# A change to a kernel

A Trainium2 kernel in raw Bass. Each change is traced through the code before it is run; then its result is given, and at the end why.

## The inputs

From the reference program:

~~~python
D_MODEL = 1024
BATCH = 1
SEQ = 512
DEPTH = 1
CHUNK = 64
Q_BLOCK = 128
POOL_WIDTH = D_MODEL // 2
POOL_WINDOWS = (2, 4, 8, 16)
N_POOL_GROUPS = len(POOL_WINDOWS)
POOL_GROUP = POOL_WIDTH // N_POOL_GROUPS
SB_HEAD_DIM = 64
SB_HEADS = (D_MODEL // 2) // SB_HEAD_DIM
SB_WIDTH = SB_HEADS * SB_HEAD_DIM
IN_WIDTH = POOL_WIDTH + 3 * SB_WIDTH
N_BRANCHES = 2
D_FF = 4 * D_MODEL
RMS_EPS = 1e-6
DEPTH_2 = 2
N_META = 16
N_A_LAYERS = DEPTH_2 // 2
N_B_LAYERS = DEPTH_2 - N_A_LAYERS
NORM_EPS = 1e-6
GDN_QK_HEADS = 8
GDN_V_HEADS = 16
GDN_DK = 128
GDN_DV = 128
GDN_CONV = 4
GDN_CHUNK = 64
GDN_QK_W = GDN_QK_HEADS * GDN_DK
GDN_V_W = GDN_V_HEADS * GDN_DV
GDN_CONV_W = 2 * GDN_QK_W + GDN_V_W
GDN_IN_W = GDN_CONV_W + GDN_V_W + 2 * GDN_V_HEADS
MLA_HEADS = 16
MLA_NOPE = 128
MLA_ROPE = 64
MLA_V = 128
MLA_Q_RANK = 256
MLA_KV_RANK = 128
MLA_QK = MLA_NOPE + MLA_ROPE
MLA_V_W = MLA_HEADS * MLA_V
MLA_IN_W = MLA_Q_RANK + MLA_V_W
ROPE_THETA = 10000.0
def setup_inputs(seed=0):
    out = dict(first_inputs(seed))
    for name, value in second_inputs(seed + 1).items():
        if name != "x":
            out[name + "_2"] = value
    return out
def setup_inputs(seed=0):
    import zlib
    import numpy as np
    out = dict(_drawn_inputs(seed))
    spreads = {}
    factors = {'pool_scale': 3.732,
     'b_gate': 8.0,
     'g_post_mix': 3.021,
     'g_pre_mlp': 3.278,
     'g_post_mlp': 3.426,
     'pre_norm_2': 2.696,
     'post_norm_2': 3.822,
     'gdn_out_norm_2': 5.064,
     'kv_norm_2': 5.725,
     'kv_latent_norm_2': 5.904,
     'mla_q_latent_norm_2': 8.0}
    for name, (base, spread) in spreads.items():
        noise = np.random.default_rng([zlib.crc32(name.encode()), seed]).standard_normal(out[name].shape)
        drawn = base * np.exp(spread * noise) if base else spread * noise
        out[name] = __import__('jax').numpy.asarray(drawn.astype(out[name].dtype))
    for name, factor in factors.items():
        out[name] = (out[name] * factor).astype(out[name].dtype)
    return out
~~~

## The kernel

This version passes the check below. Parts that the changes do not touch are left out, as marked.

~~~python
import concourse.bass as bass
import numpy as np
from concourse import mybir
from contextlib import ExitStack
F32 = mybir.dt.float32
FR = mybir.dt.float32r
BF16 = mybir.dt.bfloat16
ALU = mybir.AluOpType
ACT = mybir.ActivationFunctionType
AX = mybir.AxisListType
P = 128
D = 1024
KT = D // P
SEQ, META = 512, 16
T = META + SEQ
HALF = T // 2
PW = KT * P
RING = 4
AHEAD = 2
NG = 4
HG = 4
UNITS = tuple((2 * p + a, i) for p in range(2) for a, i in
              ((0, 0), (1, 2), (0, 1), (1, 3), (1, 0), (0, 2), (1, 1), (0, 3)))
CHUNKS = 5
# ... lines 25 to 31 left out
P_FF = P_OUT + 8
P_GDN = P_FF + 64
# ... lines 34 to 75 left out
def two(ap):
    return ap.rearrange("p (a b) -> p a b", a=2)
def build(nc, A, out):
    ctx = ExitStack()
    with ctx:
# ... lines 81 to 86 left out
        X = sb("x_res", KT * T)[:].rearrange("p (k t) -> p k t", k=KT)
# ... lines 88 to 114 left out
        HS = sb("h_split", 2 * KT * T, FR)[:].rearrange("p (h k t) -> p h k t", h=2, k=KT)
        sm_all = sb("sm", 6 * CHUNKS * (16 + HG))
        sm = sm_all[:, 0:6 * CHUNKS * 16].rearrange("p (a c n) -> p a c n", a=6, c=CHUNKS)
# ... lines 118 to 122 left out
        F = sb("work", 9408)
        with nc.sbuf_tensor("y_split", [P, 2 * KT * T], FR) as yt:
            Y = yt[:].rearrange("p (h k t) -> p h k t", h=2, k=KT)
        OV = sb("ov", 2 * KT * T)
# ... lines 127 to 132 left out
        PS = ctx.enter_context(nc.psum_tensor("ps", [P, 8, 512], F32))
        def acc2(b):
            return PS[:, b:b + 2, 0:HALF]
        def norm_scratch(t, base, n):
            v = [t[:, base + i * T:base + i * T + n] for i in range(6)]
            return dict(sq=v[0:2], sum=v[2], rs=v[3], tmp=v[4:6])
        N1 = norm_scratch(F, 6208, SEQ)
# ... lines 140 to 145 stand in the diff
        vt = vtf.rearrange("p (s c) -> p s c", s=4)
        aprob = F[:, 2048 + 8 * SEQ:2048 + 8 * SEQ + 1280]
        ABS, SPF = (ab0, ab1), (sp0, sp1)
        ge = (F[:, 8192:8704], F[:, 8704:9216])
# ... lines 150 to 168 left out
        acc1 = F[:, 0:4096].rearrange("p (k t) -> p k t", k=KT)
# ... lines 170 to 174 left out
        QKV = F[:, KT * T:2 * KT * T].rearrange("p (k t) -> p k t", k=KT)
# ... lines 176 to 209 left out
        QR = F[:, 8384:8384 + 2 * SEQ].rearrange("p (h t) -> p h t", h=2)
        rt = (F[:, 7392:7392 + T], F[:, 7920:7920 + T])
        rk = (F[:, 8448:8448 + T], wba_f[:, 0:T])
        qlat = tuple(v[:, 0:SEQ] for v in NK["tmp"])
        qsq = tuple(v[:, 0:SEQ] for v in NK["sq"])
# ... lines 215 to 223 stand in the diff
              OV[:, 912:1552].rearrange("p (c n) -> p c n", c=CHUNKS))
        rq = (OV[:, 528:1040], OV[:, 1040:1552])
        VT = OV[:, 1552:4112].rearrange("p (c n) -> p c n", c=CHUNKS)
# ... lines 227 to 236 left out
        def sem(name):
            if name not in sems:
                sems[name] = ctx.enter_context(nc.semaphore(name))
            return sems[name]
# ... lines 241 to 243 left out
        used = sem("panel_used")
        def mat(i, n=P):
            return mats[0:n, i, 0:n]
        def col(name, i=0, n=P):
            return cols[0:n, COL[name] + i:COL[name] + i + 1]
        def turn(p, i, length):
            return p if i is None else p + i * length
        def split_high(act, p, i=None, length=0):
            s = p % RING
            rounds = 16 * (p // RING + 1)
            act.wait_ge(landed[s], rounds if i is None else rounds + i * (16 * length // RING))
            if p >= RING:
                act.wait_ge(used, turn(p - RING + 1, i, length))
            act.activation(wsp[:, s, 0, :], raw[:, s, :], ACT.Copy).then_inc(hi_ready, 1)
# ... lines 258 to 266 left out
        def mm3t(pe, b, wh, wl, x, k, start, stop):
            for a in range(2):
                c = slice(a * HALF, (a + 1) * HALF)
                last = mm3(pe, PS[:, b + a, 0:HALF], wh, wl, x[:, 0, k, c], x[:, 1, k, c], start, stop)
            return last
# ... lines 272 to 275 left out
        def tile_512(pe, p, b, x, i=None, length=0, x_ready=None, signal=True):
            pe.wait_ge(lo_ready, turn(p + 1, i, length))
            for kt in range(KT):
                if x_ready is not None:
                    pe.wait_ge(*split_ready(x_ready, kt + 1))
                last = mm3(pe, PS[:, b, :], *panel(p, kt), x[:, 0, kt, META:T], x[:, 1, kt, META:T],
                           kt == 0, kt == KT - 1)
            last.then_inc(used, 1)
        def tile_T(pe, p, b, x, i=None, length=0, x_ready=None):
            pe.wait_ge(lo_ready, turn(p + 1, i, length))
            for kt in range(KT):
                if x_ready is not None:
                    pe.wait_ge(*split_ready(x_ready, kt + 1))
                last = mm3t(pe, b, *panel(p, kt), x, kt, kt == 0, kt == KT - 1)
            last.then_inc(used, 1)
        NORMS = ["n1", "nA", "n2", "nB", "n3", "nC", "n4", "nD"]
        SPLITS = ["n1", "n2", "n3", "n4", "n5"]
        SCALED = ["n1", "n3"]
# ... lines 294 to 299 stand in the diff
                   "norm_sum": (ON_DVE, KT - 2), "norm_mean": (ON_DVE, 1), "norm_branch": (ADDS, KT),
                   "norm_added": (ADDS, len(DVE_ADDS)), "norm_added_pool": (ADDS, len(POOL_ADDS)),
# ... lines 302 to 308 stand in the diff
        def split_ready(tag, k):
            return sem("norm_lo"), nth("norm_lo", tag, k)
        def added(tag, k):
            if k in POOL_ADDS:
                return sem("norm_added_pool"), nth("norm_added_pool", tag, POOL_ADDS.index(k) + 1)
            return sem("norm_added"), nth("norm_added", tag, DVE_ADDS.index(k) + 1)
        def squares_read(tag, k):
            if tag in ON_PE:
                return sem("norm_acc"), nth("norm_acc", tag, k + 1)
            return sem("norm_sum"), nth("norm_sum", tag, max(1, k))
        def norm_square(act, tag, src, N, kt, ready=None):
            if ready is not None:
                act.wait_ge(*ready(kt))
            if kt >= 2:
                act.wait_ge(*squares_read(tag, kt - 2))
            act.activation(N["sq"][kt % 2], src(kt), ACT.Square).then_inc(sem("norm_sq"), 1)
        def norm_squares(act, tag, src, N, ready=None):
            for kt in range(KT):
                norm_square(act, tag, src, N, kt, ready)
        def norm_sum_step(dve, tag, N, kt):
            dve.wait_ge(sem("norm_sq"), nth("norm_sq", tag, kt + 1))
# ... lines 330 to 336 left out
        def norm_mean(pe, tag, N, wide, b=4, m=MEAN_D):
            if tag in ON_PE:
                for kt in range(KT):
                    pe.wait_ge(sem("norm_sq"), nth("norm_sq", tag, kt + 1))
                    for a in range(2 if wide else 1):
                        w = HALF if wide else SEQ
                        last = pe.matmul(PS[:, b + a, 0:w], mat(m), N["sq"][kt % 2][:, a * w:(a + 1) * w],
                                         start=kt == 0, stop=kt == KT - 1)
                    last.then_inc(sem("norm_acc"), 1)
                return
            pe.wait_ge(*squares_read(tag, KT - 2))
            parts = ((b, slice(0, HALF)), (b + 1, slice(HALF, T))) if wide else ((b, slice(0, SEQ)),)
            for bank_, r in parts:
                pe.matmul(PS[:, bank_, 0:r.stop - r.start], mat(m), N["sum"][:, r], start=True, stop=False,
                          skip_group_check=True)
            pe.wait_ge(sem("norm_sq"), nth("norm_sq", tag, KT))
            for bank_, r in parts:
                last = pe.matmul(PS[:, bank_, 0:r.stop - r.start], mat(m), N["sq"][(KT - 1) % 2][:, r],
                                 start=False, stop=True, skip_group_check=True)
            last.then_inc(sem("norm_mean"), 1)
        def norm_rsqrt(act, tag, N, wide, b=4, to=None):
            if tag in ON_PE:
                act.wait_ge(*squares_read(tag, KT - 1))
            else:
                act.wait_ge(sem("norm_mean"), nth("norm_mean", tag, 1))
            src = acc2(b) if wide else PS[:, b, :]
            dst = two(N["rs"]) if wide else N["rs"]
            act.activation(dst, src, ACT.Ln, bias=col("eps")).then_inc(sem("norm_ln"), 1)
            act.wait_ge(sem("norm_ln"), nth("norm_ln", tag, 1))
            act.activation(N["rs"] if to is None else to, N["rs"], ACT.Exp, scale=-0.5).then_inc(sem("norm_rs"), 1)
        def norm_apply(dve, tag, src, gain, N, lo_at, need=None):
            dve.wait_ge(sem("norm_rs"), nth("norm_rs", need or tag, 1))
            for kt in range(KT + 1):
                if kt < KT:
                    if kt >= 2:
                        dve.wait_ge(*split_ready(tag, kt - 1))
                    dve.scalar_tensor_tensor(out=N["tmp"][kt % 2], in0=src(kt), scalar=col(gain, kt),
                                             in1=N["rs"], op0=ALU.mult, op1=ALU.mult)\
                       .then_inc(sem("norm_scaled"), 1)
                if kt:
                    dve.wait_ge(sem("norm_hi"), nth("norm_hi", tag, kt))
                    dve.tensor_tensor(lo_at(1, kt - 1), N["tmp"][(kt - 1) % 2],
                                      lo_at(0, kt - 1).bitcast(F32), ALU.subtract)\
                       .then_inc(sem("norm_lo"), 1)
        def norm_high(act, tag, N, at):
# ... lines 382 to 388 stand in the diff
                    dve.wait_ge(*added(tag, kt - 2))
                dve.scalar_tensor_tensor(out=N["tmp"][kt % 2], in0=src(kt), scalar=col(gain, kt),
                                         in1=rs, op0=ALU.mult, op1=ALU.mult)\
                   .then_inc(sem("norm_branch"), 1)
                if kt in DVE_ADDS:
# ... lines 394 to 399 stand in the diff
                act.wait_ge(*ready)
            act.activation(dst, src, ACT.Copy, scale=col(gain, kt)).then_inc(sem("norm_hi"), 1)
        def gained_low(dve, tag, kt, dst, src, gain, hi):
            dve.wait_ge(sem("norm_hi"), nth("norm_hi", tag, kt + 1))
            dve.scalar_tensor_tensor(out=dst, in0=src, scalar=col(gain, kt), in1=hi.bitcast(F32),
                                     op0=ALU.mult, op1=ALU.subtract).then_inc(sem("norm_lo"), 1)
        def norm_add_odd(pool, tag, N, c):
            for kt in POOL_ADDS:
# ... lines 408 to 413 stand in the diff
        def nth_conv(g, t):
            return gst(g, 12, 16 + t + 1)
        def nth_z(g, t):
# ... lines 417 to 458 left out
            return sem("norm_sq"), nth("norm_sq", "nD", KT * h + k + 1)
# ... lines 460 to 462 left out
            return sem("norm_mean"), nth("norm_mean", "nD", h + 1)
# ... lines 464 to 466 left out
            return sem("norm_branch"), nth("norm_branch", "nD", KT * h + k + 1)
        def tail_done(h, k):
            if k in POOL_ADDS:
                return sem("norm_added_pool"), nth("norm_added_pool", "nD", len(POOL_ADDS) * h + POOL_ADDS.index(k) + 1)
# ... lines 471 to 481 left out
            return sem("norm_sq"), nth("norm_sq", "nA", j + 1 if j < MIX_WHOLE else j + 4 * h + 1)
# ... lines 483 to 485 left out
            return sem("norm_mean"), nth("norm_mean", "nA", h + 1)
        def mix_root(name, h):
            return sem(name), nth(name, "nA", h + 1)
        def mix_branch(h, k):
            return sem("norm_branch"), nth("norm_branch", "nA", KT * h + k + 1)
        def mix_added(h, k):
            if k in POOL_ADDS:
                return sem("norm_added_pool"), nth("norm_added_pool", "nA", len(POOL_ADDS) * h + POOL_ADDS.index(k) + 1)
            return sem("norm_added"), nth("norm_added", "nA", len(DVE_ADDS) * h + DVE_ADDS.index(k) + 1)
        def mix_high(h, k):
            return sem("norm_hi"), nth("norm_hi", "n2", KT * h + k + 1)
        def mix_low(h, k):
            return sem("norm_lo"), nth("norm_lo", "n2", KT * h + k + 1)
        block = ctx.enter_context(nc.Block())
        @block.sync
        def _(sp):
# ... lines 502 to 514 left out
            def refill(p, i=None, length=0):
                sp.wait_ge(lo_ready, turn(p + 1, i, length))
                src = A["w"][p + RING] if i is None else \
                    A["w"][bass.ds(i * length + (p + RING), 1)].rearrange("a p n -> p (a n)")
                sp.dma_start(raw[:, p % RING, :], src).then_inc(landed[p % RING], 16)
# ... lines 520 to 522 left out
            def gdn_group(g, first):
                def weights(j):
                    refill(turn(*gdn_panel(j, g)))
                def m_out(c):
                    sp.wait_ge(sem("g_m1"), gst(g, CHUNKS, ORDER.index(c) + 1))
                    if not first:
                        sp.wait_ge(sem("lanes_moved"), gst(g, ROWS_IN, 0))
                    sp.dma_start(m_home[HG * (c - 1):HG * c, 0:P * P].rearrange("h (p n) -> p h n", p=P), M[c])\
                      .then_inc(sem("lanes_moved"), 16)
                def decays_in(g):
                    for c in range(LATER):
                        sp.dma_start(GR[32 * c:32 * c + 2, g % 2, :].bitcast(F32).rearrange("a (h t) -> a h t", h=HG),
                                     g_home[:, 32 * c + HG * g:32 * c + HG * g + HG, :])\
                          .then_inc(sem("rows_moved"), 16)
# ... lines 537 to 543 stand in the diff
                    decays_in(0)
                for j in range(2, 6):
                    weights(j)
# ... lines 547 to 551 left out
                sp.wait_ge(sem("lanes_moved"), gst(g, ROWS_IN, M_OUT))
                if not first:
                    sp.wait_ge(sem("g_t16"), gst(g, LATER, 0))
# ... lines 555 to 557 left out
                if g < NG - 1:
                    sp.wait_ge(sem("g_gr2"), gst(g, LATER, 0))
                    decays_in(g + 1)
                sp.wait_ge(sem("g_lane"), gst(g, LANE_OPS, LANE_OPS))
                sp.dma_start(w_home[0], lane_w).then_inc(sem("lanes_moved"), 16)
                sp.dma_start(w_home[1], lane_wt).then_inc(sem("lanes_moved"), 16)
                sp.wait_ge(sem("lanes_moved"), gst(g, ROWS_IN, W_OUT))
# ... lines 565 to 583 left out
        def _(pool):
# ... lines 585 to 593 left out
                    pool.tensor_tensor(X[:, k, c], X[:, k, c], N1["tmp"][1][:, MIX_HALVES[h]], ALU.add)\
                        .then_inc(sem("norm_added_pool"), 1)
# ... lines 596 to 608 left out
            def gdn_group(g, first):
# ... lines 610 to 613 left out
                def eliminate(k):
                    n = BLK - 1 - k
                    tmp = lane_tmp[:, 0:n * k].rearrange("p (i j) -> p i j", j=k)
# ... lines 617 to 691 left out
                    pool.tensor_tensor(X[:, k, real(r)], X[:, k, real(r)], N2r["tmp"][1][:, r], ALU.add)\
                        .then_inc(sem("norm_added_pool"), 1)
        @block.scalar
        def _(act):
# ... lines 696 to 809 left out
                act.activation(N1["sq"][j % 2][:, r], mixf[:, j, r], ACT.Square).then_inc(sem("norm_sq"), 1)
# ... lines 811 to 816 left out
                act.activation(N1["rs"][:, r], N1["rs"][:, r], ACT.Exp, scale=-0.5).then_inc(sem("norm_rs"), 1)
# ... lines 818 to 821 left out
                   .then_inc(sem("norm_hi"), 1)
# ... lines 823 to 852 left out
            def square_ff(m):
                norm_square(act, "nB", lambda k: acc1[:, k, :], N1, m, lambda k: (sem("ff_add"), 8 + 24 + k + 1))
            def ff_round(r, last=False, first=False):
                for m in range(8):
# ... lines 857 to 867 left out
                    act.activation(Y[:, 0, m, REAL], relu2[b], ACT.Copy).then_inc(sem("ff_hi"), 1)
# ... lines 869 to 873 left out
            with act.Fori(1, 3) as r:
                ff_round(r)
            ff_round(3, last=True)
# ... lines 877 to 898 stand in the diff
                act.activation(decay_split[:, 0, :], PS[:, 7, 0:P], ACT.Copy).then_inc(sem("ba_act"), 1)
            def decay_sums():
# ... lines 901 to 910 stand in the diff
                    act.wait_ge(*added("nB", k))
                act.dma_start(x_home, X).then_inc(sem("x_moved"), 16)
            def gdn_group(g, first):
                def split_ahead(j):
                    p, i, length = gdn_panel(j, g)
                    split_high(act, p + AHEAD, i, length)
                def bank(b, w, parts=P):
                    return PS[0:parts, b, :].rearrange("p (h n) -> p h n", h=HG)[:, :, 0:w]
                def conv_exp(t):
                    act.wait_ge(sem("g_conv"), gst(g, 8, t + 1))
                    if t >= 2:
                        act.wait_ge(sem("g_act"), gst(g, 8, t - 1))
                    act.activation(ee[t % 2], cv[t % 2][:, 0:T], ACT.Exp, scale=-1.0).then_inc(sem("sig_exp"), 1)
                def lnexp(t):
                    sigmoid(act, nth_conv(g, t), ee[t % 2], ee[t % 2])
                def l2_square(t):
# ... lines 927 to 929 left out
                    act.activation(l2s[t % 2], QKV[:, t, :], ACT.Square).then_inc(sem("l2_sq"), 1)
                def l2_rsqrt(t):
# ... lines 932 to 935 left out
                    act.activation(two(l2r[t % 2]), acc2(6), ACT.Ln, bias=col("eps")).then_inc(sem("l2_ln"), 1)
                    act.wait_ge(sem("l2_ln"), c)
                    act.activation(l2r[t % 2], l2r[t % 2], ACT.Exp, scale=-0.5).then_inc(sem("l2_rs"), 1)
                def decays(c):
# ... lines 940 to 944 left out
                    for h in range(HG):
                        act.activation(e[:, h, :], PS[0:n, DECAY_BANK[c], h * P:h * P + n], ACT.Abs,
                                       scale=1.0 if c else -1.0,
                                       bias=smg[0:n, 2, c, h:h + 1]).then_inc(sem("g_eabs"), 1)
                    act.wait_ge(sem("g_eabs"), gst(g, CHUNKS * HG, (k + 1) * HG))
                    act.activation(e, e, ACT.Exp, scale=-1.0).then_inc(sem("g_e"), 1)
                def level_0():
# ... lines 952 to 961 stand in the diff
                    decay_sums()
                    lnexp(0)
                    decay_rest()
                    park()
# ... lines 966 to 974 left out
                    lnexp(2)
                    split_ahead(3)
                    l2_rsqrt(1)
# ... lines 978 to 983 stand in the diff
                    lnexp(0)
                    split_ahead(1)
                    l2_square(0)
# ... lines 987 to 1018 left out
                for s, (l, c) in enumerate(STEPS):
# ... lines 1020 to 1027 left out
                    src = PS[:, s % 2, :].rearrange("p (h n) -> p h n", h=HG)
# ... lines 1029 to 1116 left out
            act.activation(NK["sq"][0], rt[1], ACT.Square).then_inc(sem("lat_act"), 1)
# ... lines 1118 to 1126 left out
            act.activation(gate_rs, NK["rs"][:, META:T], ACT.Copy).then_inc(sem("lat_act"), 1)
# ... lines 1128 to 1138 left out
            def mla_group(g, first):
                last_panel = MLA_FIRST if first else 12
                def split_ahead(j):
                    if j < last_panel:
                        p, i, length = mla_panel(j, g)
                        split_high(act, p + AHEAD, i, length)
# ... lines 1145 to 1209 left out
                act.activation(N2r["sq"][k % 2][:, r], accT[:, k, real(r)], ACT.Square).then_inc(sem("norm_sq"), 1)
# ... lines 1211 to 1213 left out
                act.activation(N2r["rs"][:, r], PS[:, 0, r], ACT.Ln, bias=col("eps")).then_inc(sem("norm_ln"), 1)
                act.wait_ge(*tail_root("norm_ln", h))
                act.activation(tail_rs(h), N2r["rs"][:, r], ACT.Exp, scale=-0.5).then_inc(sem("norm_rs"), 1)
# ... lines 1217 to 1224 left out
        def _(dve):
# ... lines 1226 to 1250 left out
            def pool_front(g):
                steps = g * (g + 1) // 2
                dve.wait_ge(sem("proj_ev"), g + 1)
                src, w = pa, 1
                for k in range(g + 1):
# ... lines 1256 to 1261 left out
                    src, w = dst, 2 * w
# ... lines 1263 to 1349 left out
                dve.tensor_tensor(total, N1["sq"][0][:, r] if j == 1 else total, N1["sq"][j % 2][:, r], ALU.add)\
# ... lines 1351 to 1356 left out
                dve.scalar_tensor_tensor(out=N1["tmp"][k % 2][:, r], in0=mixf[:, k, r], scalar=col("g_post_mix", k),
                                         in1=N1["rs"][:, r], op0=ALU.mult, op1=ALU.mult)\
                   .then_inc(sem("norm_branch"), 1)
                if k in DVE_ADDS:
                    dve.wait_ge(*mix_branch(h, k))
                    dve.tensor_tensor(X[:, k, c], X[:, k, c], N1["tmp"][k % 2][:, r], ALU.add)\
# ... lines 1363 to 1368 left out
                   .then_inc(sem("norm_lo"), 1)
# ... lines 1370 to 1403 left out
            dve.wait_ge(sem("norm_rs"), nth("norm_rs", "n2", 1))
            dve.wait_ge(sem("acc_zero"), 1)
            def ff_round(r, last=False):
                for m in range(8):
                    b, c = m % 2, gst(r, 8, m + 1)
                    dve.wait_ge(used, turn(P_FF + m + 1, r, 16))
                    if m >= 2:
                        dve.wait_ge(sem("ff_sq"), gst(r, 8, m - 1))
                    dve.scalar_tensor_tensor(out=relu[b], in0=PS[:, m % 4, :], scalar=0.0, in1=N1["rs"],
                                             op0=ALU.max, op1=ALU.mult).then_inc(sem("ff_relu"), 1)
# ... lines 1414 to 1416 left out
                for m in range(8):
                    dve.wait_ge(used, turn(P_FF + 8 + m + 1, r, 16))
                    dve.wait_ge(sem("ff_add"), gst(r, 8, m + 1))
                    dve.tensor_tensor(acc1[:, m, :], acc1[:, m, :], PS[:, m % 4, :], ALU.add)\
                       .then_inc(sem("ff_add"), 1)
                    if last and m >= 2:
                        norm_sum_step(dve, "nB", N1, m - 1)
# ... lines 1424 to 1462 stand in the diff
                def tile_used(j):
                    p, i, length = gdn_panel(j, g)
                    dve.wait_ge(used, turn(p + 1, i, length))
                def group_rows():
                    dve.tensor_copy(smg[:, :, :, :].rearrange("p a c n -> p (a c) n"),
                                    sm[:, :, :, bass.ds(4 * g, 4)].rearrange("p a c n -> p (a c) n"))\
                       .then_inc(sem("g_smg"), 1)
                def group_taps():
                    dve.tensor_copy(cwg[:, :], conv_w[:, bass.ds(32 * g, 32)]).then_inc(sem("g_smg"), 1)
                def taps(t):
# ... lines 1473 to 1479 stand in the diff
                        k = 3 - late
                        shifted = two(y[:, late:late + T])
                        dve.wait_ge(sem("g_taps"), gst(g, 24, 3 * t + late))
                        dve.scalar_tensor_tensor(out=shifted, in0=x, scalar=cwg[:, 4 * t + k:4 * t + k + 1],
                                                 in1=shifted, op0=ALU.mult, op1=ALU.add)\
                           .then_inc(sem("g_taps") if late < 3 else sem("g_conv"), 1)
# ... lines 1486 to 1515 left out
                def attend(c):
                    n = tokens(c)[1]
                    k = ORDER.index(c)
                    src = PS[0:META, 4, 2 * P:4 * P].rearrange("p (h n) -> p h n", h=2)[:, :, 0:META] \
# ... lines 1520 to 1523 left out
                    dve.tensor_tensor(a, pairs(src, n, n), a, ALU.mult).then_inc(sem("g_at"), 1)
# ... lines 1525 to 1533 left out
                       .then_inc(sem("g_u16"), 1)
                def copy_z(t):
                    tile_used(8 + t)
                    dve.tensor_copy(two(zrow[t]), acc2((0, 2, 6, 6)[t])).then_inc(sem("z_copy"), 1)
# ... lines 1538 to 1551 stand in the diff
                    dve.wait_ge(sem("g_smg"), gst(g, 2, 2))
                    taps(0)
                    conv_clamp(0)
# ... lines 1555 to 1751 left out
            dve.wait_ge(sem("norm_rs"), nth("norm_rs", "nC", 1))
# ... lines 1753 to 1755 left out
                dve.scalar_tensor_tensor(out=NK["tmp"][k % 2], in0=accT[:, k, :], scalar=col("post_norm_0", k),
                                         in1=NK["rs"], op0=ALU.mult, op1=ALU.mult)\
                   .then_inc(sem("norm_branch"), 1)
                if k in DVE_ADDS:
                    dve.wait_ge(sem("x_in1" if k > 1 else "x_in0"), 32)
                    dve.wait_ge(sem("norm_branch"), nth("norm_branch", "nC", k + 1))
                    dve.tensor_tensor(X[:, k, :], X[:, k, :], NK["tmp"][k % 2], ALU.add).then_inc(sem("norm_added"), 1)
# ... lines 1763 to 1771 left out
            dve.wait_ge(sem("norm_rs"), nth("norm_rs", "n4", 1))
            dve.tensor_tensor(two(rt[1]), acc2(0), two(NK["rs"]), ALU.mult).then_inc(sem("lat_dve"), 1)
# ... lines 1774 to 1783 left out
            dve.tensor_tensor(krope, rk[0], NK["rs"], ALU.mult).then_inc(sem("lat_dve"), 1)
            def scaled_latent(t):
                dve.wait_ge(used, P_KV + 2 + t + 1)
                dve.tensor_tensor(qlat[t], PS[:, 6 + t, :], NK["rs"][:, META:T], ALU.mult).then_inc(sem("lat_dve"), 1)
# ... lines 1788 to 1807 left out
            def mla_group(g, first):
# ... lines 1809 to 1849 left out
                for u in range(17):
# ... lines 1851 to 1877 left out
                    if u:
# ... lines 1879 to 1883 left out
                        if b:
                            src, dst = PS[:, 2, 0:P * (i + 1)], PT[1][:, 1:i + 2, :]
                        else:
                            src, dst = PS[:, 0, 0:P * (i + 2)], PT[0][:, 0:i + 2, :]
# ... lines 1888 to 1907 left out
                dve.tensor_tensor(total, N2r["sq"][0][:, r] if k == 1 else total, N2r["sq"][k % 2][:, r],
                                  ALU.add).then_inc(sem("norm_sum"), 1)
            def tail_norm(h, k):
                r = TAIL_HALVES[h]
                c, tmp = real(r), N2r["tmp"][k % 2][:, r]
# ... lines 1913 to 1917 left out
                   .then_inc(sem("norm_branch"), 1)
# ... lines 1919 to 1937 left out
        def _(pe):
# ... lines 1939 to 2073 left out
                          skip_group_check=True).then_inc(sem("norm_mean"), 1)
# ... lines 2075 to 2112 left out
            def ff_round(r, last=False, first=False):
# ... lines 2114 to 2116 left out
                else:
                    pe.wait_ge(lo_ready, turn(P_FF + 2, r, 16))
                    for kt in range(KT):
                        for m in range(2):
                            last_ = mm3(pe, PS[:, m, :], *panel(P_FF + m, kt), HS[:, 0, kt, REAL],
                                        HS[:, 1, kt, REAL], kt == 0, kt == KT - 1)
                            if kt == KT - 1:
                                last_.then_inc(used, 1)
# ... lines 2125 to 2131 left out
                for m in range(8):
# ... lines 2133 to 2135 left out
                    for kt in range(KT):
                        if m == 0:
                            pe.wait_ge(sem("ff_lo"), gst(r, 8, kt + 1))
                        last = mm3(pe, PS[:, m % 4, :], *panel(P_FF + 8 + m, kt), Y[:, 0, kt, REAL], Y[:, 1, kt, REAL],
                                   kt == 0, kt == KT - 1)
                    last.then_inc(used, 1)
            ff_round(0, first=True)
            with pe.Fori(1, 3) as r:
# ... lines 2144 to 2158 stand in the diff
                        last = pe.matmul(gcp[:, cs, a, :], mats[0:n, m, :], sm[0:n, 1, cs, :], start=True, stop=True)
                last.then_inc(sem("ba_pe"), 1)
                for c in range(1, CHUNKS):
                    last = pe.matmul(PS[32 * (c - 1):32 * (c - 1) + 16, 7, 0:P], sm[:, 1, c, :], mat(TRI_U),
                                     start=True, stop=True)
                last.then_inc(sem("ba_pe"), 1)
            def gdn_group(g, first):
                def ready(j):
                    p, i, length = gdn_panel(j, g)
                    pe.wait_ge(lo_ready, turn(p + 1, i, length))
                def part(j, kt):
                    return panel(gdn_panel(j, g)[0], kt)
                def project(j, b, k0=0, k1=KT):
                    if k0 == 0:
                        ready(j)
                    for kt in range(k0, k1):
                        last = mm3t(pe, b, *part(j, kt), HS, kt, kt == 0, kt == KT - 1)
                    if k1 == KT:
                        last.then_inc(used, 1)
# ... lines 2178 to 2203 left out
                def level_0():
                    n = META
                    pe.wait_ge(sem("g_t0"), gst(g, 1, 1))
                    carry_wait(pe, n)
                    for h in range(HG):
# ... lines 2209 to 2239 stand in the diff
                    l2_sum(1)
                    pe.wait_ge(sem("g_conv"), 3)
                    project(4, 0, 0, 4)
# ... lines 2243 to 2266 left out
                    pe.wait_ge(sem("g_conv"), gst(g, 8, 1))
# ... lines 2268 to 2270 left out
                    pe.wait_ge(sem("g_conv"), gst(g, 8, 2))
# ... lines 2272 to 2274 left out
                    pe.wait_ge(sem("g_conv"), gst(g, 8, 3))
# ... lines 2276 to 2285 left out
                pe.wait_ge(sem("g_conv"), gst(g, 8, 4))
                project(5, 2)
                l2_sum(3)
                pe.wait_ge(sem("g_conv"), gst(g, 8, 5))
                project(6, 0)
                pe.wait_ge(sem("g_conv"), gst(g, 8, 6))
# ... lines 2292 to 2299 left out
                pe.wait_ge(sem("g_conv"), gst(g, 8, 7))
# ... lines 2301 to 2304 left out
                pe.wait_ge(sem("g_conv"), gst(g, 8, 8))
# ... lines 2306 to 2526 left out
            pe.wait_ge(sem("norm_rs"), nth("norm_rs", "nC", 1))
# ... lines 2528 to 2533 left out
                pe.wait_ge(sem("norm_sq"), nth("norm_sq", "n4", kt + 1))
# ... lines 2535 to 2537 left out
                last.then_inc(sem("norm_acc"), 1)
# ... lines 2539 to 2552 left out
            def mla_group(g, first):
# ... lines 2554 to 2556 left out
                def part(j, kt):
                    return panel(mla_panel(j, g)[0], kt)
# ... lines 2559 to 2704 left out
                          skip_group_check=True).then_inc(sem("norm_mean"), 1)
# ... lines 2706 to 2801 left out
def kernel(**inputs):
# ... lines 2803 to 2806 left out
    A = {k[3:]: nc.dram_tensor(k, v.shape, mybir.dt.from_np(v.dtype), kind="ExternalInput").ap()
# ... lines 2808 to 2813 left out
~~~

## The check

Each version is built for the chip and then run in the instruction-level simulator with its race detector on. The run must end, and the outputs must be finite and agree with the reference within bounds. A version can fail by a data race, a semaphore race, a deadlock, NaN or inf, wrong values, a read of memory that it has not written, or a refusal by the build. The simulator fills memory that was never written with NaN and refuses most reads of bytes that still belong to an earlier tile.

## Change 1, to the kernel above

~~~diff
--- before.py
+++ after.py
@@ -140,6 +140,7 @@
         N2 = norm_scratch(OV, 0, T)
         N2r = norm_scratch(OV, 0, SEQ)
         NK = norm_scratch(F, 4224, T)
+        N3 = dict(sq=(F[:, 4224:4752], F[:, 4752:5280]), rs=F[:, 6864:7392], tmp=(F[:, 7392:7920], F[:, 7920:8448]))
         gates = F[:, 0:8192].rearrange("p (m t) -> p m t", m=16)
         att = F[:, 2048:8192].rearrange("p (m t) -> p m t", t=SEQ)
         qf, kf, vf, vtf, ab0, ab1, sp0, sp1 = (att[:, i, :] for i in range(8))
@@ -215,9 +216,9 @@
         qrs = NK["sum"][:, 0:SEQ]
         ckv = AUX[:, 0:2 * T].rearrange("p (h t) -> p h t", h=2)
         cq = AUX[:, 2 * T:2 * T + 4 * SEQ].rearrange("p (h k t) -> p h k t", h=2, k=2)
-        ba_e = OV[:, 3200:3440].rearrange("p (a c n) -> p a c n", a=3, c=CHUNKS)
-        al_e = OV[:, 3440:3456]
-        ba_f = OV[:, 3456:3456 + T]
+        ba_e = F[:, 8976:9216].rearrange("p (a c n) -> p a c n", a=3, c=CHUNKS)
+        al_e = F[:, 9216:9232]
+        ba_f = F[:, 8448:8448 + T]
         spare = mats_all
         PR = (spare[:, 1792:1792 + 272], OV[:, 0:T])
         PT = (OV[:, 528:912].rearrange("p (c n) -> p c n", c=3),
@@ -294,6 +295,7 @@
         ADDS = ["nA", "nB", "nC", "nD"]
         ON_PE = ["n3", "n4"]
         ON_DVE = ["n1", "nA", "n2", "nB", "nC", "nD"]
+        ROOTED = (0, 1)
         POOL_ADDS = (3, 5, 7)
         DVE_ADDS = (0, 1, 2, 4, 6)
         COUNTED = {"norm_sq": (NORMS, KT), "norm_ln": (NORMS, 1), "norm_rs": (NORMS, 1), "norm_acc": (ON_PE, KT),
@@ -302,7 +304,8 @@
                    "norm_hi": (SPLITS, KT), "norm_lo": (SPLITS, KT), "norm_scaled": (SCALED, KT)}
         MORE = {("norm_sq", "nA"): 4, ("norm_sum", "nA"): 3, ("norm_mean", "nA"): 1, ("norm_ln", "nA"): 1,
                 ("norm_rs", "nA"): 1, ("norm_branch", "nA"): KT, ("norm_added", "nA"): len(DVE_ADDS),
-                ("norm_added_pool", "nA"): len(POOL_ADDS), ("norm_hi", "n2"): KT, ("norm_lo", "n2"): KT}
+                ("norm_added_pool", "nA"): len(POOL_ADDS), ("norm_hi", "n2"): KT, ("norm_lo", "n2"): KT,
+                ("norm_hi", "n3"): KT, ("norm_lo", "n3"): KT, ("norm_branch", "nB"): len(ROOTED)}
         def nth(name, tag, k):
             tags, per = COUNTED[name]
             return sum(per + MORE.get((name, t), 0) for t in tags[:tags.index(tag)]) + k
@@ -382,7 +385,7 @@
             for kt in range(KT):
                 act.wait_ge(sem("norm_scaled"), nth("norm_scaled", tag, kt + 1))
                 act.activation(at(0, kt), N["tmp"][kt % 2], ACT.Copy).then_inc(sem("norm_hi"), 1)
-        def norm_add(dve, tag, src, gain, N, c, rs):
+        def norm_add(dve, tag, src, gain, N, c, rs, after=None):
             dve.wait_ge(sem("norm_rs"), nth("norm_rs", tag, 1))
             for kt in range(KT):
                 if kt >= 2:
@@ -394,6 +397,11 @@
                     dve.wait_ge(sem("norm_branch"), nth("norm_branch", tag, kt + 1))
                     dve.tensor_tensor(X[:, kt, c], X[:, kt, c], N["tmp"][kt % 2], ALU.add)\
                        .then_inc(sem("norm_added"), 1)
+                if after is not None and kt >= 2:
+                    after(kt - 2)
+            if after is not None:
+                after(KT - 2)
+                after(KT - 1)
             dve.wait_ge(*added(tag, KT - 1))
         def gained_high(act, tag, kt, dst, src, gain, ready=None):
             if ready is not None:
@@ -408,6 +416,10 @@
                 pool.wait_ge(sem("norm_branch"), nth("norm_branch", tag, kt + 1))
                 pool.tensor_tensor(X[:, kt, c], X[:, kt, c], N["tmp"][1], ALU.add)\
                     .then_inc(sem("norm_added_pool"), 1)
+        def whole_ready(k):
+            return split_ready("n3", KT + k + 1)
+        def rooted(t):
+            return sem("norm_branch"), nth("norm_branch", "nB", KT + t + 1)
         REAL, ALL = slice(META, T), slice(0, T)
         def hs(c):
             return lambda part, kt: HS[:, part, kt, c]
@@ -537,7 +549,7 @@
                 weights(0)
                 weights(1)
                 if first:
-                    sp.wait_ge(sem("ba_dve"), 7)
+                    sp.wait_ge(sem("ba_dve"), 8)
                     sp.dma_start(g_home.rearrange("a p t -> p a t"), decay_split.bitcast(F32))\
                       .then_inc(sem("rows_moved"), 16)
                     sp.wait_ge(sem("rows_moved"), 16)
@@ -877,22 +889,25 @@
             square_ff(7)
             norm_rsqrt(act, "nB", N1, False, to=PS[:, 7, :])
             act.wait_ge(sem("late_in"), 64)
-            norm_squares(act, "n3", lambda k: X[:, k, :], N2, ready=lambda k: added("nB", k))
-            norm_rsqrt(act, "n3", N2, True)
-            norm_high(act, "n3", N2, hs(ALL))
-            def gates_front():
-                act.wait_ge(sem("ba_pe"), 1)
-                act.activation(two(ba_f[0:32, :]), PS[0:32, 6:8, 0:HALF], ACT.Copy).then_inc(sem("ba_act"), 1)
+            for k in range(KT):
+                norm_square(act, "n3", lambda k: X[:, k, :], N3, k, lambda k: added("nB", k))
+                gained_high(act, "n3", k, Y[:, 0, k, :], X[:, k, :], "pre_norm_0")
+                if k in (2, 4):
+                    split_high(act, P_GDN + AHEAD + k // 2 - 1)
+            norm_rsqrt(act, "n3", N3, True)
+            def high_whole(k):
+                act.wait_ge(sem("norm_scaled"), nth("norm_scaled", "n3", k + 1))
+                act.activation(HS[:, 0, k, :], N3["tmp"][k % 2], ACT.Copy).then_inc(sem("norm_hi"), 1)
             def gates_middle():
                 act.wait_ge(sem("ba_pe"), 2)
                 act.activation(ba_e[:, 0, :, :], PS[:, 6, 0:160].rearrange("p (c n) -> p c n", c=CHUNKS)[:, :, 0:16],
                                ACT.Exp, scale=-1.0).then_inc(sem("ba_act"), 1)
                 act.activation(al_e, rows_ab[:, 0:16], ACT.Exp).then_inc(sem("ba_act"), 1)
-                act.wait_ge(sem("ba_dve"), 1)
+                act.wait_ge(sem("ba_dve"), 2)
                 act.activation(ba_e[:, 2, :, :], ba_e[:, 1, :, :], ACT.Abs).then_inc(sem("ba_act"), 1)
+                act.wait_ge(sem("ba_act"), 3)
+                act.activation(ba_e[:, 2, :, :], ba_e[:, 2, :, :], ACT.Exp, scale=-1.0).then_inc(sem("ba_act"), 1)
                 act.wait_ge(sem("ba_act"), 4)
-                act.activation(ba_e[:, 2, :, :], ba_e[:, 2, :, :], ACT.Exp, scale=-1.0).then_inc(sem("ba_act"), 1)
-                act.wait_ge(sem("ba_act"), 5)
                 act.activation(ba_e[:, 2, :, :], ba_e[:, 2, :, :], ACT.Ln, bias=1.0).then_inc(sem("ba_act"), 1)
             def decay_high():
                 act.wait_ge(sem("ba_pe"), 4)
@@ -901,10 +916,10 @@
                 gcp = PS[:, 6, 0:160].rearrange("p (c a n) -> p c a n", c=CHUNKS, a=2)
                 act.activation(sm[:, 2, :, :], gcp[:, :, 0, :], ACT.Copy).then_inc(sem("ba_act"), 1)
                 act.activation(sm[:, 5, :, :], gcp[:, :, 1, :], ACT.Exp).then_inc(sem("ba_act"), 1)
-                act.wait_ge(sem("ba_act"), 9)
+                act.wait_ge(sem("ba_act"), 8)
                 act.activation(sm[:, 3, :, :], sm[:, 2, :, :], ACT.Exp).then_inc(sem("ba_act"), 1)
             def decay_rest():
-                act.wait_ge(sem("ba_dve"), 8)
+                act.wait_ge(sem("ba_dve"), 9)
                 act.activation(sm[:, 4, :, :], sm[:, 4, :, :], ACT.Exp).then_inc(sem("ba_act"), 1)
             def park():
                 for k in range(KT):
@@ -952,10 +967,9 @@
                     act.wait_ge(sem("g_u0ps"), gst(g, 1, 1))
                     act.wait_ge(sem("g_act"), gst(g, 8, 8))
                     act.activation(U[0][0:META, :, 0:META], bank(4, META, META), ACT.Copy).then_inc(sem("g_u0"), 1)
-                split_ahead(0)
                 if first:
-                    gates_front()
-                    split_ahead(1)
+                    for k in range(KT):
+                        high_whole(k)
                     gates_middle()
                     conv_exp(0)
                     decay_high()
@@ -978,6 +992,7 @@
                     decays(3)
                     decays(4)
                 else:
+                    split_ahead(0)
                     decays(1)
                     decays(2)
                     conv_exp(0)
@@ -1424,39 +1439,59 @@
             with dve.Fori(0, 3) as r:
                 ff_round(r)
             ff_round(3, last=True)
-            norm_add(dve, "nB", lambda k: acc1[:, k, :], "g_post_mlp", N1, REAL, PS[:, 7, :])
             dve.wait_ge(sem("late_in"), 64)
             dve.memset(tiny[:, 8:9], 0.0).then_inc(sem("g_add"), 8)
-            norm_apply(dve, "n3", lambda k: X[:, k, :], "pre_norm_0", N2, hs(ALL))
+            def low_plain(k):
+                gained_low(dve, "n3", k, Y[:, 1, k, :], X[:, k, :], "pre_norm_0", Y[:, 0, k, :])
+            norm_add(dve, "nB", lambda k: acc1[:, k, :], "g_post_mlp", N1, REAL, PS[:, 7, :], low_plain)
+            def scaled_whole(k):
+                dve.wait_ge(sem("norm_rs"), nth("norm_rs", "n3", 1))
+                if k >= 2:
+                    dve.wait_ge(*whole_ready(k - 2))
+                dve.scalar_tensor_tensor(out=N3["tmp"][k % 2], in0=X[:, k, :], scalar=col("pre_norm_0", k),
+                                         in1=N3["rs"], op0=ALU.mult, op1=ALU.mult).then_inc(sem("norm_scaled"), 1)
+            def low_whole(k):
+                dve.wait_ge(sem("norm_hi"), nth("norm_hi", "n3", KT + k + 1))
+                dve.tensor_tensor(HS[:, 1, k, :], N3["tmp"][k % 2], HS[:, 0, k, :].bitcast(F32), ALU.subtract)\
+                   .then_inc(sem("norm_lo"), 1)
+            def rows_rooted():
+                dve.wait_ge(sem("ba_pe"), 1)
+                dve.tensor_tensor(two(ba_f[0:32, :]), PS[0:32, 6:8, 0:HALF], two(N3["rs"][0:32, :]), ALU.mult)\
+                   .then_inc(sem("ba_dve"), 1)
+            def tile_rooted(t):
+                dve.wait_ge(used, P_GDN + t + 1)
+                dve.tensor_tensor(two(QKV[:, t, :]), acc2(2 * t), two(N3["rs"]), ALU.mult)\
+                   .then_inc(sem("norm_branch"), 1)
             def gates_front():
                 ba = PS[:, 6, 0:160].rearrange("p (c n) -> p c n", c=CHUNKS)
-                dve.wait_ge(sem("ba_act"), 2)
+                dve.wait_ge(sem("ba_act"), 1)
                 dt_row = rows_ab[:, 16:32].unsqueeze(1).to_broadcast([P, CHUNKS, 16])
                 dve.tensor_tensor(ba_e[:, 1, :, :], ba[:, :, 16:32], dt_row, ALU.add).then_inc(sem("ba_dve"), 1)
                 dve.tensor_scalar(ba_e[:, 0, :, :], ba_e[:, 0, :, :], 1.0, None, ALU.add).then_inc(sem("ba_dve"), 1)
+                dve.wait_ge(sem("ba_dve"), 3)
+                dve.reciprocal(sm[:, 0, :, :], ba_e[:, 0, :, :]).then_inc(sem("ba_dve"), 1)
+            def gates_end():
+                dve.wait_ge(sem("ba_act"), 5)
                 dve.wait_ge(sem("ba_dve"), 2)
-                dve.reciprocal(sm[:, 0, :, :], ba_e[:, 0, :, :]).then_inc(sem("ba_dve"), 1)
-                dve.wait_ge(sem("ba_act"), 6)
-                dve.wait_ge(sem("ba_dve"), 1)
                 dve.scalar_tensor_tensor(out=ba_e[:, 1, :, :], in0=ba_e[:, 1, :, :], scalar=0.0,
                                          in1=ba_e[:, 2, :, :], op0=ALU.max, op1=ALU.add).then_inc(sem("ba_dve"), 1)
-                dve.wait_ge(sem("ba_dve"), 4)
-                dve.wait_ge(sem("ba_act"), 3)
+                dve.wait_ge(sem("ba_dve"), 5)
+                dve.wait_ge(sem("ba_act"), 2)
                 dve.tensor_tensor(ba_e[:, 1, :, :], ba_e[:, 1, :, :],
                                   al_e.unsqueeze(1).to_broadcast([P, CHUNKS, 16]), ALU.mult)\
                    .then_inc(sem("ba_dve"), 1)
-                dve.wait_ge(sem("ba_dve"), 5)
+                dve.wait_ge(sem("ba_dve"), 6)
                 dve.tensor_scalar(sm[:, 1, :, :], ba_e[:, 1, :, :], -1.0, None, ALU.mult).then_inc(sem("ba_dve"), 1)
             def decay_low():
-                dve.wait_ge(sem("ba_act"), 7)
+                dve.wait_ge(sem("ba_act"), 6)
                 dve.tensor_tensor(decay_split[:, 1, :], PS[:, 7, 0:P], decay_split[:, 0, :].bitcast(F32),
                                   ALU.subtract).then_inc(sem("ba_dve"), 1)
             def decay_rest():
                 gcp = PS[:, 6, 0:160].rearrange("p (c a n) -> p c a n", c=CHUNKS, a=2)
-                dve.wait_ge(sem("ba_act"), 9)
+                dve.wait_ge(sem("ba_act"), 8)
                 dve.tensor_tensor(sm[:, 4, :, :], gcp[:, :, 1, :], sm[:, 2, :, :], ALU.subtract)\
                    .then_inc(sem("ba_dve"), 1)
-                dve.wait_ge(sem("ba_act"), 10)
+                dve.wait_ge(sem("ba_act"), 9)
                 dve.tensor_tensor(sm[:, 3, :, :], sm[:, 3, :, :], sm[:, 0, :, :], ALU.mult).then_inc(sem("ba_dve"), 1)
             dve.wait_ge(sem("acc_zero"), 2)
             def gdn_group(g, first):
@@ -1473,7 +1508,11 @@
                     x, y = acc2(2 * (t % 2)), cv[t % 2]
                     if t >= 2:
                         dve.wait_ge(sem("g_act"), gst(g, 8, t - 1))
-                    tile_used(t)
+                    if first and t in ROOTED:
+                        x = two(QKV[:, t, :])
+                        dve.wait_ge(*rooted(t))
+                    else:
+                        tile_used(t)
                     dve.tensor_scalar(two(y[:, 0:T]), x, cwg[:, 4 * t + 3:4 * t + 4], None, ALU.mult)\
                        .then_inc(sem("g_taps"), 1)
                     for late in range(1, 4):
@@ -1538,14 +1577,27 @@
                 group_taps()
                 if first:
                     dve.wait_ge(sem("g_smg"), 1)
+                    scaled_whole(0)
+                    scaled_whole(1)
+                    for k in range(2, KT):
+                        low_whole(k - 2)
+                        scaled_whole(k)
+                        if k == 3:
+                            rows_rooted()
+                        if k == 5:
+                            gates_front()
+                            tile_rooted(0)
+                    low_whole(KT - 2)
+                    low_whole(KT - 1)
+                    gates_end()
                     taps(0)
-                    gates_front()
+                    tile_rooted(1)
                     conv_clamp(0)
                     decay_low()
                     decay_rest()
                     gated(0)
-                    dve.wait_ge(sem("ba_dve"), 9)
-                    dve.wait_ge(sem("ba_act"), 11)
+                    dve.wait_ge(sem("ba_dve"), 10)
+                    dve.wait_ge(sem("ba_act"), 10)
                     group_rows()
                 else:
                     group_rows()
@@ -2144,15 +2196,14 @@
                 ff_round(r)
             ff_round(3, last=True)
             norm_mean(pe, "nB", N1, False)
-            norm_mean(pe, "n3", N2, True)
             def gates_turned():
-                pe.wait_ge(sem("ba_act"), 1)
+                pe.wait_ge(sem("ba_dve"), 1)
                 for c in range(CHUNKS):
                     o = tokens(c)[0]
                     last = pe.transpose(PS[:, 6, 32 * c:32 * c + 32], ba_f[0:32, o:o + P], mat(IDENT, 32))
                 last.then_inc(sem("ba_pe"), 1)
             def decay_sums():
-                pe.wait_ge(sem("ba_dve"), 6)
+                pe.wait_ge(sem("ba_dve"), 7)
                 gcp = PS[:, 6, 0:160].rearrange("p (c a n) -> p c a n", c=CHUNKS, a=2)
                 for n, cs in ((META, slice(0, 1)), (P, slice(1, CHUNKS))):
                     for a, m in enumerate((TRI_U, ONES)):
@@ -2209,31 +2260,52 @@
                         last = pe.transpose(quads(4, h, n, n), TN[0][0:n, h, 0:n], mat(IDENT, n))
                     last.then_inc(sem("g_u0ps"), 1)
                 if first:
+                    def square_sum(kt):
+                        pe.wait_ge(sem("norm_sq"), nth("norm_sq", "n3", kt + 1))
+                        for a in range(2):
+                            last = pe.matmul(PS[:, 4 + a, 0:HALF], mat(MEAN_D),
+                                             N3["sq"][kt % 2][:, a * HALF:(a + 1) * HALF],
+                                             start=kt == 0, stop=kt == KT - 1)
+                        last.then_inc(sem("norm_acc"), 1)
+                    def plain(j, kt):
+                        pe.wait_ge(*split_ready("n3", kt + 1))
+                        last = mm3t(pe, 2 * j, *part(j, kt), Y, kt, kt == 0, kt == KT - 1)
+                        if kt == KT - 1:
+                            last.then_inc(used, 1)
                     ready(0)
+                    ready(1)
+                    for kt in range(KT):
+                        square_sum(kt)
+                        if kt % 2:
+                            plain(0, kt // 2)
+                            plain(1, kt // 2)
                     for kt in range(KT):
                         pe.wait_ge(*split_ready("n3", kt + 1))
                         w = [wba_all[:, half * 256 + 32 * kt:half * 256 + 32 * kt + P] for half in range(2)]
-                        last = mm3t(pe, 6, *w, HS, kt, kt == 0, kt == KT - 1)
-                        if kt == KT - 1:
-                            last.then_inc(sem("ba_pe"), 1)
-                        last = mm3t(pe, 0, *part(0, kt), HS, kt, kt == 0, kt == KT - 1)
+                        last = mm3t(pe, 6, *w, Y, kt, kt == 0, kt == KT - 1)
+                    last.then_inc(sem("ba_pe"), 1)
+                    for kt in range(4, KT):
+                        plain(0, kt)
+                    gates_turned()
+                    for kt in range(4, KT):
+                        plain(1, kt)
+                    pe.wait_ge(*rooted(0))
+                    ready(2)
+                    for kt in range(KT):
+                        pe.wait_ge(*whole_ready(kt))
+                        last = mm3t(pe, 0, *part(2, kt), HS, kt, kt == 0, kt == KT - 1)
+                        if kt == 2:
+                            decay_sums()
                     last.then_inc(used, 1)
-                    project(1, 2, 0, 3)
-                    gates_turned()
-                    project(1, 2, 3, 6)
-                    decay_sums()
-                    project(1, 2, 6)
-                    pe.wait_ge(sem("g_conv"), 1)
-                    project(2, 0)
+                    pe.wait_ge(*rooted(1))
+                    project(3, 2, 0, 4)
                     pe.wait_ge(sem("rows_moved"), 16 + 64)
-                    pe.wait_ge(sem("ba_act"), 11)
-                    pe.wait_ge(sem("ba_dve"), 9)
+                    pe.wait_ge(sem("ba_act"), 10)
+                    pe.wait_ge(sem("ba_dve"), 10)
                     decay_rows(6, 1).then_inc(sem("g_gr"), 1)
                     decay_rows(7, 2).then_inc(sem("g_gr"), 1)
                     decay_rows(4, 3).then_inc(sem("g_gr"), 1)
                     decay_rows(5, 4).then_inc(sem("g_gr"), 1)
-                    pe.wait_ge(sem("g_conv"), 2)
-                    project(3, 2, 0, 4)
                     pe.wait_ge(sem("g_eabs"), 2 * HG)
                     l2_sum(0)
                     project(3, 2, 4)
~~~

### Trace

1. The hunks in the diff's order.
   - Scratch: N3 is new in F, with sq 4224..5280, rs 6864..7392 and tmp 7392..8448. ba_e, al_e and ba_f move from OV to F 8448..9232.
   - Counts: `ROOTED` is added, and `MORE` gives n3 eight further `norm_hi` and `norm_lo` and nB two further `norm_branch`.
   - `norm_add` takes `after`. `whole_ready` and `rooted` are new.
   - SP: the `ba_dve` wait goes from 7 to 8.
   - ACT: squares interleave with `gained_high` into Y, and two `split_high` calls move earlier. `high_whole` replaces `norm_high`. The ACT `gates_front` goes, and the `ba_act` numbers shift.
   - DVE: `low_plain`, `scaled_whole`, `low_whole`, `rows_rooted`, `tile_rooted`, `gates_front` and `gates_end`. `taps` takes rooted tiles from QKV.
   - PE: `square_sum` into banks 4 and 5, `plain` tiles 0 and 1 from Y into banks 0..3, rows into banks 6 and 7, then tiles 2 and 3 from HS.

2. N3 against N1. N1 has sq at 6208 and 6736, sum at 7264, rs at 7792, and tmp at 8320 and 8848. N3's rs overlaps N1's sq[1] and sum, and N3's tmp overlaps N1's sum, rs and tmp[0]. Is N1 still read when N3 is written? `norm_rsqrt(act, "n3", ...)` waits for `norm_acc` of the eighth square. That square waited for `added("nB", 7)`, and nB's mean was finished before its root. `scaled_whole` follows `norm_rs` of n3 and DVE's final `added(tag, KT - 1)` wait. The overlaps are ordered.

3. Y and OV. Y's `with nc.sbuf_tensor` closes before OV is made, with the same size, so they may share bytes. That explains why N2 and ba_e leave OV. Is `taps(0)`, which writes `cv[0]` while PE may still read Y for tile 1, safe? The placement of cv is in a left-out line, so this stays open and is not relied on.

4. Panel splits. At k = 2 the call is `split_high(act, P_GDN + AHEAD + 0)`, and at k = 4 it is the panel after that. They wait for `used` of P_GDN - 1 and P_GDN, both met by the feed-forward tiles. `weights(0)` and `weights(1)` on SP come before the `ba_dve` wait. The removed `split_ahead(0)` and `split_ahead(1)` of the first group are covered.

5. The first phase. DVE at kt = 2 runs `after(0)`, which waits for `norm_hi` of k = 0. ACT gives it after `added("nB", 0)`, already issued. At kt = 7, `after(5)` needs ACT's square 5, which needs `norm_acc` for square 3. PE reaches `square_sum(3)` after `plain(0, 0)` and `plain(1, 0)`, which need only `low_plain(0)`. Square 7 needs `square_sum(5)`, behind `plain(.,1)`, which needs `low_plain(1)`. `low_plain(6)` and `low_plain(7)` run before DVE's last wait. This phase makes progress.

6. PSUM in that phase. Bank 7 holds nB's root, read by every branch step. PE's rows write banks 6 and 7 only after the `split_ready("n3", 1)` to `split_ready("n3", 8)` waits. PE had already waited for only four of these in the plain loop, so does a row write at kt = 0 precede DVE's last read of bank 7? `square_sum(7)` came earlier on PE. It needs ACT's square 7, hence `added("nB", 7)`, hence branch 7. The bank is free. Banks 4 and 5 are written after nB's Ln, which the later ACT squares follow.

7. Numbering of `ba_dve` and `ba_act`.
   - DVE gives: rows 1; `gates_front` 2, 3, 4; `gates_end` 5, 6, 7; `decay_low` 8; `decay_rest` 9, 10. Waits of 7 on PE, 8 on SP, 9 on ACT and 10 on PE all match.
   - ACT gives: `gates_middle` 1 to 5; `decay_high` 6; `decay_sums` 7, 8, 9; `decay_rest` 10. The old chain was 1 to 11, each increment at a printed place, so removing the old front shifts all by one. No other printed line increments `ba_act`.

8. The second phase, first group, by hand. ACT runs
   `for k in range(KT): high_whole(k)` and then `gates_middle()`. `high_whole(k)` starts with `act.wait_ge(sem("norm_scaled"), nth("norm_scaled", "n3", k + 1))`.
   - DVE issues `scaled_whole(0)` and `scaled_whole(1)`, and ACT answers with `high_whole(0)` and `high_whole(1)`.
   - At k = 2, `low_whole(0)` then `scaled_whole(2)`. ACT answers with 2.
   - At k = 3, `low_whole(1)`, `scaled_whole(3)`, then `rows_rooted()` waits for `ba_pe` 1. PE gives it after the Y rows, which need `norm_lo` of n3 up to 8, already given in `norm_add`. It passes.
   - At k = 4, `low_whole(2)` and `scaled_whole(4)`. ACT answers with 4.
   - At k = 5, `low_whole(3)` and `scaled_whole(5)`, so six scalings of n3 are issued. Then comes `gates_front()`, whose first line is `dve.wait_ge(sem("ba_act"), 1)`.

9. Who gives `ba_act` 1? It is the first activation of `gates_middle`, an Exp that needs `ba_pe` 2. PE's `gates_turned` does come, since it needs only `ba_dve` 1 from `rows_rooted`. But ACT must first pass `high_whole(6)` and `high_whole(7)`. `high_whole(6)` waits for the seventh n3 scaling, and `scaled_whole(6)` stands at k = 6 in the DVE loop, behind `gates_front()`. DVE waits for ACT and ACT waits for DVE.

10. Is there an escape? `norm_scaled` for n3 is incremented only by `scaled_whole`. Both streams are issued in order, and the Trainium skill describes the ScalarE and VectorE queues as strict FIFO, so neither can pull a later instruction forward. The old code had `norm_apply` finish all eight scalings before any gate wait, so it had no such ring. The cycle does not depend on timing.

11. Others behind it. PE gets through plain tile 1, then waits at `rooted(0)`, because `tile_rooted(0)` is also behind the stuck `gates_front`. SP waits for `ba_dve` 8. The new operands are ordinary: `rows_rooted` and `tile_rooted` on DVE have one PSUM input and one SBUF input each, and F's use ends at 9232 of 9408.

12. The possible cv overlap of step 3 lies after the stop, since `taps(0)` is never reached. The ring between `gates_front` on DVE and `high_whole(6)` on ACT is certain on every schedule. The forecast is a deadlock in the first GDN group, with DVE held at `ba_act` 1 and ACT at the seventh scaling.

Verdict before the run: it deadlocks (chance of passing: 3 in 100).

### Result

The version deadlocked.

~~~text
DeadlockException: Deadlock detected!
simulate(): machine quiescent with 34 timeline(s) still parked — deadlock:
  core 0 I-11025: parked on SemWait { wait: SyncWait { sync_type: semaphore, id: 124, ant_name: Some("norm_branch"), wait_mode: sem_ge_imm, wait_value: Some(25), wait_reg: None }, receive_overhead_ns: 12 }
  core 0 I-120: parked on SemWait { wait: SyncWait { sync_type: semaphore, id: 114, ant_name: Some("ba_dve"), wait_mode: sem_ge_imm, wait_value: Some(8), wait_reg: None }, receive_overhead_ns: 0 }
  core 0 I-2366: parked on SemWait { wait: SyncWait { sync_type: semaphore, id: 141, ant_name: Some("norm_scaled"), wait_mode: sem_ge_imm, wait_value: Some(15), wait_reg: None }, receive_overhead_ns: 8 }
[cut]
~~~

## Trying a fix

Steps 8 and 9 found this. `norm_scaled` 15 is 8 of n1 plus the seventh of n3: ACT in `high_whole(6)`. `norm_branch` 25 is PE at `rooted(0)`; `ba_dve` 8 is SP. DVE's `ba_act` 1 wait is cut. ACT must run `gates_middle` after `high_whole(5)`.

~~~diff
--- before.py
+++ after.py
@@ -971,5 +971,6 @@
                     for k in range(KT):
                         high_whole(k)
-                    gates_middle()
+                        if k == 5:
+                            gates_middle()
                     conv_exp(0)
                     decay_high()
@@ -1591,6 +1592,6 @@
                     low_whole(KT - 1)
                     gates_end()
+                    tile_rooted(1)
                     taps(0)
-                    tile_rooted(1)
                     conv_clamp(0)
                     decay_low()
~~~

`high_whole(5)` needs only six scalings, all before DVE's `gates_front`; `gates_middle` needs `ba_pe` 2 and `ba_dve` 2, neither behind scaling 7. Counts stay. Step 3's open overlap is likely next, so `tile_rooted(1)` moves before `taps(0)`: its `used` wait puts PE's last read of Y before the `cv` writes. That wait needs nothing later from DVE. Left-out writers of OV or F remain the main risk. Chance of passing: 73 in 100.

The patched version passed the check.

The run confirms the ring is gone: placing `gates_middle()` inside the loop cures the fault (not run on a chip). The try's "ACT must run `gates_middle` after `high_whole(5)`" is too strong: after `high_whole(3)` or `high_whole(4)` would do, and so would `gates_front()` after DVE's loop. Moving `tile_rooted(1)` guesses at left-out lines. It may add more order than needed, giving up overlap of `taps(0)` with tile 1, and no run tested it alone.

## Why change 1 failed

A wait blocks all later work of its stream, so a wait on one engine must not stand before the work that its producer on the other engine needs first. That comes from the code and from the strict FIFO that the Trainium skill's PSUM page gives for both engines. Before the change, `norm_apply` finished all eight scalings before any gate wait. A chip would hang too (not run).

The trace in hindsight. The forecast was right. Steps 8 and 9 decided it, and both hold; step 11 placed the PE and SP stops where the message shows them. The message prints no `ba_act` wait in its uncut part, so DVE's place rests on the code. The opening of step 6 is too strong: the row write at kt = 0 follows only the waits for the first four low halves, not all eight, and the bank is free by that step's own argument through `square_sum(7)`. Step 3 says that N2 leaves OV, but the diff keeps N2 there and only moves the scratch of n3 to N3. Step 11 says that F's use ends at 9232; that is the end of the new views, while `N1["tmp"][1]` runs from 8848 to 9360, still inside 9408. Neither slip touches the verdict. Step 3 left open whether `cv[0]` shares bytes with Y, since its placement is left out. The failing run stopped before `taps(0)`, and the patched version has `tile_rooted(1)` before it, so neither run answers that question.

To carry over. When work is interleaved into a loop on one engine, list at each trip what its new wait needs from the other engine, and check that the other engine's own loop reaches that producer without needing a later trip of the first.
